# A change to a kernel

A Trainium2 kernel in raw Bass. Each change is traced through the code before it is run; then its result is given, and at the end why.

## The inputs

From the reference program:

~~~python
D_MODEL = 1024
BATCH = 1
SEQ = 256
DEPTH = 2
A_HEADS = 4
A_KEY_DIM = 128
A_VAL_DIM = 128
A_KEY_WIDTH = A_HEADS * A_KEY_DIM
A_WIDTH = A_HEADS * A_VAL_DIM
HGRN_CHUNK = 64
B_WIDTH = D_MODEL - A_WIDTH
B_BLOCKS = 8
B_BLOCK_DIM = B_WIDTH // B_BLOCKS
B_CONV = 4
RG_C = 8.0
C_HEADS = 16
C_HEAD_DIM = D_MODEL // C_HEADS
Q_BLOCK = 128
D_FF = 2816
FFN_CONV = 3
EPS = 1e-6
N_EVEN = (DEPTH + 1) // 2
N_ODD = DEPTH // 2
EVEN_SIZES = (A_KEY_WIDTH, A_KEY_WIDTH, A_WIDTH, A_WIDTH, B_WIDTH, B_WIDTH)
EVEN_IN = sum(EVEN_SIZES)
ODD_SIZES = (D_MODEL, D_MODEL, D_MODEL, C_HEADS)
ODD_IN = sum(ODD_SIZES)
CTX_LEN = 256
GRID_W = 64
NORM_EPS = 1e-6
HY_WIDTH = 1024
HY_SHORT = 3
HY_EMB = 33
HY_BANDS = (HY_EMB - 1) // 2
HY_HIDDEN = 64
HY_TARGET = 1e-2
HY_SHORT_DECAY_PCT = 0.3
HY_LONG_DECAY_PCT = 1.5
ATT_HEADS = 8
ATT_KV_HEADS = 2
HEAD_DIM = 128
ATT_WIDTH = ATT_HEADS * HEAD_DIM
ROPE_THETA = 10000.0
EVEN_MIX = HY_WIDTH + ATT_WIDTH
EVEN_IN_2 = sum(EVEN_SPLITS)
ML_V = 256
def setup_inputs(seed=0):
    out = dict(first_inputs(seed))
    for name, value in second_inputs(seed + 1).items():
        if name != "x":
            out[name + "_2"] = value
    return out
def setup_inputs(seed=0):
    import zlib
    import numpy as np
    out = dict(_drawn_inputs(seed))
    spreads = {}
    factors = {'hgrn_lb_logits': 8.0,
     'rg_ba': 8.0,
     'rg_bx': 8.0,
     'ffn_conv_b': 4.518,
     'b_mod_2': 2.692,
     'g_pre_2': 5.813,
     'g_post_2': 7.382,
     'e_conv_b_2': 8.0,
     'e_filt_freq_2': 8.0,
     'e_q_norm_2': 8.0,
     'e_k_norm_2': 8.0,
     'o_conv_b_2': 200.0,
     'o_head_norm_2': 139.481}
    for name, (base, spread) in spreads.items():
        noise = np.random.default_rng([zlib.crc32(name.encode()), seed]).standard_normal(out[name].shape)
        drawn = base * np.exp(spread * noise) if base else spread * noise
        out[name] = jnp.asarray(drawn.astype(out[name].dtype))
    for name, factor in factors.items():
        out[name] = (out[name] * factor).astype(out[name].dtype)
    return out
~~~

## The kernel

This version passes the check below. Parts that the changes do not touch are left out, as marked.

~~~python
from contextlib import ExitStack
import itertools
import math
import numpy as np
import concourse.bass as bass
from concourse import mybir
F32 = mybir.dt.float32
F32R = mybir.dt.float32r
ALU = mybir.AluOpType
ACT = mybir.ActivationFunctionType
AXX = mybir.AxisListType.X
EPS = 1e-6
# ... lines 13 to 25 left out
    at, out = 0, {}
# ... lines 27 to 33 left out
    at, out = 0, {}
# ... lines 35 to 48 left out
    def at(self, *name):
        return self.sem, self.value.get(name, 0)
# ... lines 51 to 56 left out
    def wait_ge(self, sem, value):
        if value > self.waited.get(sem.name, 0):
            self.waited[sem.name] = value
            self.e.wait_ge(sem, value)
# ... lines 61 to 90 left out
    def free(self, eng, *name):
        self.freed.setdefault(name, {})[eng.mine.sem.name] = eng.last()
class Stream:
    def __init__(self):
        self.plan, self.split, self.first, self.last = [], [], {}, {}
# ... lines 96 to 105 left out
    def begin(self, *label):
        self.first[label] = len(self.plan) // TPC
    def end(self, *label):
        self.last[label] = (len(self.plan) - 1) // TPC
    def opens(self, *label):
        return self.first.get(label, 0)
# ... lines 112 to 136 left out
class Kernel:
    def __init__(self, nc, ctx, dram):
# ... lines 139 to 150 left out
        self.PSUM = [ctx.enter_context(nc.psum_tensor(f"PS{i}", [128, 512], F32)) for i in range(8)]
        self.PE, self.ACT = Signal(sem("pe_done")), Signal(sem("act_done"))
        self.DVE, self.POOL = Signal(sem("dve_done")), Signal(sem("pool_done"))
# ... lines 154 to 173 left out
        self.ps = Ring([b[:, :] for b in self.PSUM])
# ... lines 175 to 180 left out
        self.gained = Ring(tmp[0:2])
# ... lines 182 to 184 left out
        self.rings = [self.beside, self.over, self.at2, self.ps, self.sq, self.vv, self.junk, self.rb, self.shifted, self.gained,
# ... lines 186 to 224 left out
def cast_to(k, act, c):
    while k.cast <= min(c, len(k.ws.split) - 1):
        i = k.cast
        if k.ws.split[i]:
            act.wait_ge(k.s_w[i % RAW], 16 * (i // RAW + 1))
            act.wait_ge(*k.PE.at("weights", before(k, i)))
            act.e.copy(k.WH[:, i % SPL, :], k.RAWB[:, i % RAW, :]).then_inc(*act.done("wh", i))
        k.cast += 1
def rest_to(k, dve, c):
    while k.rest <= min(c, len(k.ws.split) - 1):
        i = k.rest
        if k.ws.split[i] and i != pools_chunk(k):
            rest_of(k, dve, i)
        k.rest += 1
def rest_of(k, eng, i):
    eng.wait_ge(*k.ACT.at("wh", i))
    eng.wait_ge(*k.PE.at("weights", before(k, i)))
    eng.e.tensor_tensor(k.WL[:, i % SPL, :], k.RAWB[:, i % RAW, :], k.WH[:, i % SPL, :].bitcast(F32),
                        ALU.subtract).then_inc(*eng.done("wl", i))
def pools_chunk(k):
    return k.ws.opens("odd2", "gate", 0)
def rest_done(k, i):
    return (k.POOL if i == pools_chunk(k) else k.DVE).at("wl", i)
def before(k, i):
    return max((x for x in range(i % SPL, i - SPL + 1, SPL) if k.ws.split[x]), default=None)
def weights(k, pe, split, name, kk, m, n=1):
    c, sl, ends = k.ws.tile(split, name, kk, m, n)
    if split:
        pe.wait_ge(*k.ACT.at("wh", c))
        pe.wait_ge(*rest_done(k, c))
        return (k.WH[:, c % SPL, sl], k.WL[:, c % SPL, sl]), c if ends else None
    pe.wait_ge(k.s_w[c % RAW], 16 * (c // RAW + 1))
    return k.RAWB[:, c % RAW, sl], c if ends else None
def three(pe, o, w, x, first, last):
    (wh, wl), (xh, xl) = w, x
    pe.e.matmul(o, wh, xh, start=first, stop=False)
    pe.e.matmul(o, wh, xl, start=False, stop=False)
    return pe.e.matmul(o, wl, xh, start=False, stop=last)
def project(k, pe, label, name, m, rhs, N, ready):
    k.ws.begin(*label)
    b = k.ps.take(pe, *label)[:, 0:N]
    for n, i in enumerate(TURNS):
        w, end = weights(k, pe, True, name, i, m)
        for sem, value in ready(i):
            pe.wait_ge(sem, value)
        mm = three(pe, b, w, rhs(i), n == 0, n == 7)
        if end is not None or n == 7:
            mm.then_inc(*pe.done())
        if end is not None:
            pe.mark("weights", end)
    pe.mark(*label)
    k.ws.end(*label)
def project_tokens(k, pe, label, name, kt, m, lhs, nb, width, ready, k0=0):
    k.ws.begin(*label, 0)
    b = [k.ps.take(pe, *label, n) for n in range(nb)]
    for i in range(kt):
        w, end = weights(k, pe, True, name, k0 + i, m, width // 128)
        for sem, value in ready(i):
            pe.wait_ge(sem, value)
        for n in range(nb):
            mm = three(pe, b[n][:, 0:width], lhs(i, n), w, i == 0, i == kt - 1)
            if i == kt - 1 or (end is not None and n == nb - 1):
                mm.then_inc(*pe.done())
            if i == kt - 1:
                pe.mark(*label, n)
        if end is not None:
            pe.mark("weights", end)
    k.ws.end(*label, 0)
def operand(hl, k0=0):
    return lambda i: (hl[0][:, k0 + i, :], hl[1][:, k0 + i, :])
def blocks(hl):
    return lambda i, n: tuple(v[:, i, n * 128:n * 128 + 128] for v in hl)
STAGES = ["even", "ffn0", "fox", "ffn1", "even2", "odd2"]
def stat(k, s, kind, tb):
    a = 5 * (((STAGES.index(s) % 2) * 2 + "op".index(kind)) * 4 + tb)
    return [k.NS[:, a + i:a + i + 1] for i in range(5)]
def half(h):
    return slice(512 * h, 512 * h + 512)
def squares_act(k, act, s, kind, tb, h, src):
    junk = k.junk.take(act, s, kind, tb, h)
    act.e.activation(junk, src, ACT.Square, scale=1.0 / 32, accum_out=stat(k, s, kind, tb)[h]).then_inc(
        *act.done(s, kind, tb, "ss", h))
    k.junk.free(act, s, kind, tb, h)
def squares_dve(k, dve, s, tb):
    x = k.X[:, tb, half(1)]
    junk = k.gained.take(dve, s, "p", tb)
    dve.wait_ge(*dve.last())
    dve.e.tensor_tensor_reduce(junk, x, x, 1.0, 1024 * EPS, ALU.mult, ALU.add, stat(k, s, "p", tb)[1]).then_inc(
# ... lines 313 to 319 stand in the diff
        return c0, c1, 1.0 / 1024, k.ACT.at(s, kind, tb, "ss", 0), k.DVE.at(s, kind, tb, "ss", 1)
    return v, c1, 1.0, k.DVE.at(s, kind, tb, "v"), k.ACT.at(s, kind, tb, "ss", 1)
def mean_dve(k, dve, s, kind, tb):
    c0, c1, v, r, w = stat(k, s, kind, tb)
    if not squared_by_dve(s, kind, tb):
        dve.wait_ge(*k.ACT.at(s, kind, tb, "ss", 0))
        dve.e.tensor_scalar(v, c0, EPS, None, ALU.add).then_inc(*dve.done(s, kind, tb, "v"))
def root_act(k, act, s, kind, tb):
    first, second, scale, first_in, second_in = mean_parts(k, s, kind, tb)
    r = stat(k, s, kind, tb)[3]
    act.wait_ge(k.s_cs, 16)
    act.wait_ge(*first_in)
    act.wait_ge(*second_in)
    act.e.activation(r, second, ACT.Ln, bias=first, scale=scale).then_inc(*act.done())
    act.wait_ge(*act.last())
    act.e.activation(r, r, ACT.Exp, bias=k.c_half, scale=-0.5).then_inc(*act.done(s, kind, tb, "r0"))
NEG_ROOT2 = -math.sqrt(2.0)
def root_dve(k, dve, s, kind, tb):
    first, second, scale, first_in, second_in = mean_parts(k, s, kind, tb)
    r, w = stat(k, s, kind, tb)[3:5]
    dve.wait_ge(*first_in)
    dve.wait_ge(*second_in)
    dve.e.scalar_tensor_tensor(w, second, scale, first, ALU.mult, ALU.add).then_inc(*dve.done())
    dve.wait_ge(*dve.last())
    dve.wait_ge(*k.ACT.at(s, kind, tb, "r0"))
    dve.e.scalar_tensor_tensor(w, w, r, r, ALU.mult, ALU.mult).then_inc(*dve.done())
    dve.wait_ge(*dve.last())
    dve.e.scalar_tensor_tensor(r, w, 1.5, r, ALU.subtract, ALU.mult).then_inc(*dve.done(s, kind, tb, "r"))
def gained_dve(k, dve, s, tb, h, src, gain):
    t = k.gained.take(dve, s, tb, h)
    dve.e.scalar_tensor_tensor(t, src, NEG_ROOT2, gain, ALU.mult, ALU.mult).then_inc(*dve.done(s, "gained", tb, h))
def residual_dve(k, dve, s, tb, h):
    x = k.X[:, tb, half(h)]
    dve.wait_ge(*k.DVE.at(s, "o", tb, "r"))
    dve.wait_ge(*k.DVE.at(s, "gained", tb, h))
    dve.e.scalar_tensor_tensor(x, k.gained.of(s, tb, h), stat(k, s, "o", tb)[3], x, ALU.mult, ALU.add).then_inc(
        *dve.done(s, "x", tb, h))
    k.gained.free(dve, s, tb, h)
def x_ready(k, eng, prev, tb, h):
    if prev is None:
        eng.wait_ge(k.s_x[tb], 16)
    else:
        eng.wait_ge(*k.DVE.at(prev, "x", tb, h))
def diagonal_dve(k, dve, s, tb, dg):
    dve.wait_ge(k.s_cs, 16)
    dve.wait_ge(*k.DVE.at(s, "p", tb, "r"))
    dve.e.tensor_scalar(dg, k.ident, stat(k, s, "p", tb)[3], NEG_ROOT2, ALU.mult, ALU.mult).then_inc(*dve.done(s, "diag", "p", tb))
def turn_pe(k, pe, s, q, i, n, dg, take=True):
    b = k.ps.take(pe, s, "turned", q, i) if take else k.ps.of(s, "turned", q, i)
    pe.wait_ge(*k.DVE.at(s, "diag", "p", 2 * q + n))
    for j in range(2):
        c = 128 * (2 * i + j)
        t = pe.e.matmul(b[:, 256 * j + 128 * n:256 * j + 128 * n + 128], k.X[:, 2 * q + n, c:c + 128], dg, start=True, stop=True)
    t.then_inc(*pe.done(s, "turned", q, i, n))
def high_act(k, act, s, q, j, hi, gain, shift=None):
    i, c = j // 2, 256 * (j % 2)
    if shift is None:
        act.wait_ge(k.s_ng, 16)
        act.wait_ge(*k.PE.at(s, "turned", q, i, 1))
        if j % 2:
            act.wait_ge(*k.DVE.at(s, "hl", q, j - 1))
        act.e.activation(hi, k.ps.of(s, "turned", q, i)[:, c:c + 256], ACT.Identity, scale=gain).then_inc(
            *act.done(s, "hh", q, j))
    else:
        act.wait_ge(*k.DVE.at(s, "shifted", q, j))
        act.e.activation(hi, k.whole(s, q).of(s, q, j), ACT.Copy).then_inc(*act.done(s, "hh", q, j))
def low_dve(k, dve, s, q, j, hi, lo, gain):
    i, c = j // 2, 256 * (j % 2)
    dve.wait_ge(k.s_ng, 16)
    dve.wait_ge(*k.ACT.at(s, "hh", q, j))
    dve.e.scalar_tensor_tensor(lo, k.ps.of(s, "turned", q, i)[:, c:c + 256], gain, hi.bitcast(F32), ALU.mult,
                               ALU.subtract).then_inc(*dve.done(s, "hl", q, j))
    if j % 2:
        k.ps.free(dve, s, "turned", q, i)
def whole_dve(k, dve, s, q, j, gain, shift):
    i, c = j // 2, 256 * (j % 2)
    x = k.whole(s, q).take(dve, s, q, j)
    dve.wait_ge(*k.PE.at(s, "turned", q, i, 1))
    dve.e.tensor_scalar(x, k.ps.of(s, "turned", q, i)[:, c:c + 256], gain, shift, ALU.mult, ALU.add).then_inc(
        *dve.done(s, "shifted", q, j))
    if j % 2:
        k.ps.free(dve, s, "turned", q, i)
def low_of_whole(k, eng, s, q, j, hi, lo):
    eng.wait_ge(*k.ACT.at(s, "hh", q, j))
    eng.e.tensor_tensor(lo, k.whole(s, q).of(s, q, j), hi.bitcast(F32), ALU.subtract).then_inc(*eng.done(s, "hl", q, j))
    k.whole(s, q).free(eng, s, q, j)
def high_shifted_act(k, act, s, q, j, hi, gain, shift):
    i, c = j // 2, 256 * (j % 2)
    act.wait_ge(*k.PE.at(s, "turned", q, i, 1))
    if j % 2:
        act.wait_ge(*k.DVE.at(s, "hl", q, j - 1))
    act.e.activation(hi, k.ps.of(s, "turned", q, i)[:, c:c + 256], ACT.Identity, bias=shift, scale=gain).then_inc(
        *act.done(s, "hh", q, j))
    x = k.over.take(act, s, q, j)
    act.wait_ge(*act.last())
    act.e.activation(x, hi.bitcast(F32), ACT.Identity, bias=shift, scale=-1.0).then_inc(*act.done(s, "over", q, j))
def low_shifted_dve(k, dve, s, q, j, lo, gain):
    i, c = j // 2, 256 * (j % 2)
    dve.wait_ge(*k.ACT.at(s, "over", q, j))
    dve.e.scalar_tensor_tensor(lo, k.ps.of(s, "turned", q, i)[:, c:c + 256], gain, k.over.of(s, q, j), ALU.mult,
                               ALU.add).then_inc(*dve.done(s, "hl", q, j))
    k.over.free(dve, s, q, j)
    if j % 2:
        k.ps.free(dve, s, "turned", q, i)
def normed_ready(k, s, qs=(0,), low=None):
    return lambda i: [w for q in qs for w in (k.ACT.at(s, "hh", q, i), (low(k, q, i) if low else k.DVE).at(s, "hl", q, i))]
TURNS = [0, 2, 4, 6, 1, 3, 5, 7]
LAST = [2, 3, 0, 1]
MOD_BANKS = [(0, 1), (2,), (3, 4), (5,), (6, 7), (8, 9), (10,), (11,)]
SEAM_BANKS = {"ffn0": (0, 1), "fox": (2, 3), "ffn1": (4,), "even2": (5,)}
SIDE = {1: (7168, 11008, 4096, 3072), 2: (-2, -3, 12032, 1024), 4: (0, 1024, 2048, 3072), 5: (4096, 5120, 6144, 7168),
        7: (3328, 12544, -2, -3), 9: (4096, 5120, 6144, 12544)}
class Seam:
    def __init__(self, s, t, gain, shift=None, diag=None, hh=None, q=0):
        self.s, self.t, self.gain, self.shift, self.diag, self.hh, self.q = s, t, gain, shift, diag, hh, q
    def opens(self, k):
        return k.ws.opens(self.t, *{"even": ("f", 0), "fox": ("fc",), "even2": ("x1", 0), "odd2": ("gate", 0)}.get(
            self.t, ("up", 0)))
    def high(self, j):
        return self.hh[0][:, j, 256 * self.q:256 * self.q + 256]
    def low(self, j):
        return self.hh[1][:, j, 256 * self.q:256 * self.q + 256]
def seam_act(k, act, m):
    first, second = 2 * m.q, 2 * m.q + 1
# ... lines 444 to 449 stand in the diff
    if m.s:
        put_out(first, 0)
        put_out(first, 1)
        root_act(k, act, m.s, "o", first)
# ... lines 454 to 464 stand in the diff
        for tb in (first, second):
            taken_in(tb, 0)
# ... lines 467 to 473 stand in the diff
            else:
                high_act(k, act, m.t, m.q, j, m.high(j), m.gain(j), m.shift and m.shift(j))
            if n == 3:
                cast_to(k, act, m.opens(k) + 1)
# ... lines 478 to 484 stand in the diff
        dve.wait_ge(k.s_gain, 32 * gain)
        mean_dve(k, dve, m.s, "o", first)
        gained(first, 0)
        gained(first, 1)
# ... lines 489 to 504 stand in the diff
        if m.t:
            squares_dve(k, dve, m.t, second)
    elif m.t:
        mean_dve(k, dve, m.t, "p", first)
        root_dve(k, dve, m.t, "p", first)
        diagonal_dve(k, dve, m.t, first, m.diag[0])
    if m.t:
        mean_dve(k, dve, m.t, "p", second)
        root_dve(k, dve, m.t, "p", second)
        diagonal_dve(k, dve, m.t, second, m.diag[1])
        rest_to(k, dve, m.opens(k))
        for n, j in enumerate(TURNS):
            if m.shift and n % 2:
                i = TURNS[n - 1]
                whole_dve(k, dve, m.t, m.q, j, m.gain(j), m.shift(j))
# ... lines 520 to 526 stand in the diff
def seam_pool(k, pool, m):
    for j in TURNS[1::2] if m.shift else ():
        low_of_whole(k, pool, m.t, m.q, j, m.high(j), m.low(j))
def seam_pe(k, pe, m):
    banks = SEAM_BANKS.get(m.t, ()) if m.s else ()
    chunks = [4 * g + i for b in banks for g in MOD_BANKS[b] for i in range(4)]
    for n in range(2):
        for u in chunks[6:] if n else chunks[:6]:
            mod_pe(k, pe, u)
        for i in range(4):
            turn_pe(k, pe, m.t, m.q, i, n, m.diag[n], n == 0)
    if banks:
        for h in range(2):
            k.ps.drop(m.s, "out", 1, h)
def out_pe(k, pe, s, name, ks, kt, lhs, ready, tile=lambda i: i):
    if ks[0] == 0:
        for tb in range(2):
            for h in range(2):
                k.ps.hold(pe, s, "out", tb, h)
    late = []
    for i in ks:
        if i < kt - 3:
            k.ws.begin(s, "out", i)
            w, c = weights(k, pe, True, name, tile(i), 0, 8)
            k.ws.end(s, "out", i)
            for sem, value in ready(i):
                pe.wait_ge(sem, value)
            for tb in range(2):
                for h in range(2):
                    mm = three(pe, k.ps.of(s, "out", tb, h), lhs(i, tb), (w[0][:, half(h)], w[1][:, half(h)]), i == 0, False)
            mm.then_inc(*pe.done("weights", c))
        else:
            late.append(i)
    for tb in range(2 if late else 0):
        for h, i in [(h, i) for h in range(2) for i in late] if tb else [(h, i) for i in late for h in range(2)]:
            if (tb, h) == (0, 0):
                k.ws.begin(s, "out", i)
                w, c = weights(k, pe, True, name, tile(i), 0, 8)
                k.ws.end(s, "out", i)
                k.late[i] = w, c
                for sem, value in ready(i):
                    pe.wait_ge(sem, value)
            w, c = k.late[i]
            mm = three(pe, k.ps.of(s, "out", tb, h), lhs(i, tb), (w[0][:, half(h)], w[1][:, half(h)]), i == 0, i == kt - 1)
            if (tb, h) == (1, 1):
                mm.then_inc(*pe.done("weights", c))
            elif i == kt - 1:
                mm.then_inc(*pe.done())
            if i == kt - 1:
                pe.mark(s, "out", tb, h)
                if tb == 0:
                    k.ps.drop(s, "out", tb, h)
    if late:
        k.ws.end(s, "out")
def out_ahead(k, eng, s, ks, split):
    for i in ks:
        split(k, eng, min(k.ws.chunk(s, "out", i) + 2, k.ws.chunk(s, "out")))
def rstd_act(k, act, s, N, n, loaded=False):
    r, b = k.rb.take(act, s, "r")[:, 0:N], k.ps.of(s, "ss")[:, 0:N]
    if not loaded:
        act.e.preload_act_table_set(LNEXP)
    act.wait_ge(*k.PE.at(s, "ss"))
    act.e.activation(r, b, ACT.Ln, bias=k.c_eps, scale=1.0 / n).then_inc(*act.done(s, "ln"))
    act.wait_ge(*act.last())
    act.e.activation(r, r, ACT.Exp, scale=-0.5).then_inc(*act.done(s, "r0"))
def rstd_dve(k, dve, s, N, n):
    v, r, b = k.vv.take(dve, s, "v")[:, 0:N], k.rb.of(s, "r")[:, 0:N], k.ps.of(s, "ss")[:, 0:N]
    dve.wait_ge(*k.ACT.at(s, "ln"))
    dve.e.tensor_scalar(v, b, 1.0 / n, EPS, ALU.mult, ALU.add).then_inc(*dve.done())
    k.ps.free(dve, s, "ss")
    dve.wait_ge(*k.ACT.at(s, "r0"))
    dve.wait_ge(*dve.last())
    dve.e.scalar_tensor_tensor(v, v, -0.5, r, ALU.mult, ALU.mult).then_inc(*dve.done())
    dve.wait_ge(*dve.last())
    dve.e.tensor_tensor(v, v, r, ALU.mult).then_inc(*dve.done())
    dve.wait_ge(*dve.last())
    dve.e.scalar_tensor_tensor(r, v, 1.5, r, ALU.add, ALU.mult).then_inc(*dve.done(s, "r"))
    k.vv.free(dve, s, "v")
def square_sum_pe(k, pe, s, nb, N):
    b = k.ps.take(pe, s, "ss")[:, 0:N]
# ... lines 607 to 611 left out
    pe.mark(s, "ss")
# ... lines 613 to 618 left out
    bank, p = mod_bank(g)
# ... lines 620 to 695 left out
def seams(k):
# ... lines 697 to 703 left out
    def shift(l, q):
        return lambda j: k.mod(l, j, q)
    return {"even": Seam(None, "even", gain(0), None, diag(4096, 5120), hh),
# ... lines 707 to 709 left out
            "even2": Seam("ffn1", "even2", gain2(0, 0), shift(0, 0), diag(11392, 12416), hh2),
            "ctx": Seam(None, "even2", gain2(0, 1), shift(0, 1), diag(11392, 12416), hh2, 1),
            "odd2": [Seam("even2", "odd2", gain2(1, q), shift(1, q), diag(*((8192, 9216), (4096, 5120))[q]), hh2, q) for q in range(2)],
            "end": Seam("odd2", None, None)}
# ... lines 714 to 724 left out
def head_root_act(k, act, s):
    b, act_ = k.ps.of(s, "ss")[:, 0:256], act.e.activation
    r, q = k.rb.take(act, s, "r")[:, 0:256], k.vv.take(act, s, "v")[:, 0:256]
    act.wait_ge(*k.PE.at(s, "ss"))
# ... lines 729 to 733 left out
def head_root_dve(k, dve, s):
    r, q, b = k.rb.of(s, "r")[:, 0:256], k.vv.of(s, "v")[:, 0:256], k.ps.of(s, "ss")[:, 0:256]
    dve.wait_ge(*k.ACT.at(s, "r0"))
    dve.e.scalar_tensor_tensor(q, b, 128 * EPS, q, ALU.add, ALU.mult).then_inc(*dve.done())
    k.ps.free(dve, s, "ss")
# ... lines 739 to 752 left out
        self.R, self.I = (k.X[:, 2 + i, :].rearrange("p (j t) -> p j t", j=4) for i in range(2))
# ... lines 754 to 810 left out
    for kind in "fxq":
# ... lines 812 to 820 left out
    for kind in "gy":
# ... lines 822 to 826 left out
    for kind, n, p in EVEN_STEPS:
# ... lines 828 to 832 left out
def even_act(k, act):
# ... lines 834 to 836 left out
    cast_to(k, act, k.ws.opens(s, "f", 0) + 2)
# ... lines 838 to 844 left out
    def first(kind, h):
# ... lines 846 to 857 left out
    for h in range(4):
        act_(L.F[:, h, :], first("f", h), ACT.Sigmoid).then_inc(*act.done(s, "f", h))
        k.ps.free(act, s, "f", h)
    for h in range(4):
        act_(L.XF[:, h, :], first("x", h), ACT.Identity, bias=k.P("rcb", h),
             scale=k.P("rcw", 12 + h)).then_inc(*act.done(s, "xf", h))
    for h in range(4):
        act_(L.Q[:, h, :], first("q", h), ACT.Sigmoid).then_inc(*act.done(s, "q", h))
# ... lines 866 to 876 left out
    for h in range(4):
        act_(L.G[:, h, :], first("g", h), ACT.Tanh, scale=0.5).then_inc(*act.done(s, "g", h))
# ... lines 879 to 892 left out
    v0 = k.ws.opens(s, "v", 0)
    cast_to(k, act, v0 + 2)
    for j in range(4):
        act_(L.YG[:, j, :], first("y", j), ACT.Gelu_apprx_tanh).then_inc(*act.done(s, "gelu", j))
# ... lines 897 to 913 left out
    for kind, h, p in EVEN_STEPS:
# ... lines 915 to 954 left out
def even_dve(k, dve):
# ... lines 956 to 959 left out
    rest_to(k, dve, k.ws.opens(s, "f", 0) + 2)
# ... lines 961 to 1037 left out
    v0 = k.ws.opens(s, "v", 0)
# ... lines 1039 to 1072 left out
    for kind, h, p in EVEN_STEPS:
# ... lines 1074 to 1143 left out
def ffn_pe(k, pe, l):
# ... lines 1145 to 1153 left out
    for j in range(22):
        for m in (j, j + 22):
            project(k, pe, (s, "up", m), f"ffn_up{l}", m, operand(L.HH), 256, ready)
        banks = SEAM_BANKS[s]
# ... lines 1158 to 1179 left out
def ffn_act(k, act, l):
# ... lines 1181 to 1185 left out
    for j, p in FFN_STEPS:
        if p == 0:
# ... lines 1188 to 1203 left out
            elif ffn_ctx(l, j) is not None:
                m = seams(k)["ctx"]
                for i in (2 * ffn_ctx(l, j), 2 * ffn_ctx(l, j) + 1):
                    high_act(k, act, m.t, 1, i, m.high(i), m.gain(i), m.shift(i))
# ... lines 1208 to 1247 left out
def ffn_dve(k, dve, l):
    L, v = Ffn(k, l), dve.e
    s = L.s
    for j, p in FFN_STEPS:
        if p == 0:
# ... lines 1253 to 1261 left out
            if j < len(SEAM_BANKS[s]):
                mod_turn_dve(k, dve, SEAM_BANKS[s][j])
# ... lines 1264 to 1276 left out
            elif ffn_ctx(l, j) is not None:
                m = seams(k)["ctx"]
                for i in (2 * ffn_ctx(l, j), 2 * ffn_ctx(l, j) + 1):
                    whole_dve(k, dve, m.t, 1, i, m.gain(i), m.shift(i))
# ... lines 1281 to 1338 left out
def fox_pe(k, pe):
# ... lines 1340 to 1343 left out
    for c in range(2):
        mod_turn_pe(k, pe, SEAM_BANKS[s][c])
        project_tokens(k, pe, (s, "v", c), "odd_w_in", 8, 16 + 4 * c, blocks(L.HH), 2, 512, ready)
        k.ps.drop("mod", SEAM_BANKS[s][c])
# ... lines 1348 to 1443 left out
def fox_dve(k, dve):
# ... lines 1445 to 1457 left out
    for c in range(2):
        mod_turn_dve(k, dve, SEAM_BANKS[s][c])
        c0 = k.ws.opens(s, "v", c, 0)
# ... lines 1461 to 1485 left out
                v.tensor_tensor_reduce(x, k.ps.of(s, "S", h, qb)[:, 0:end], L.MASK[:, 256 - end:256], 1.0, 3e38, ALU.add,
                                       ALU.min, nm).then_inc(*dve.done(s, "max", h, qb))
# ... lines 1488 to 1566 left out
        kind, i, p = steps[n]
# ... lines 1568 to 1707 left out
    act.e.activation(x, k.ps.of(s, kind, j), ACT.Tanh, scale=0.5).then_inc(*act.done(s, kind, j))
# ... lines 1709 to 1734 left out
    for tb in range(2):
# ... lines 1736 to 1744 left out
    for tb in range(2):
# ... lines 1746 to 1750 left out
    for tb in range(2):
# ... lines 1752 to 1755 left out
def even2_pe(k, pe):
# ... lines 1757 to 1760 left out
    for kind, j in CONV_STEPS:
        q, c = SPEC_UNITS[j % 4]
        if kind == "p":
            project(k, pe, (s, "x1", j), "e_w_in", 8 + j, rhs, 512, ready)
            if j == 0:
                mod_turn_pe(k, pe, SEAM_BANKS[s][0])
            project(k, pe, (s, "cv", j), "e_w_in", 16 + j, rhs, 512, ready)
            if j == 0:
                k.ps.drop("mod", SEAM_BANKS[s][0])
# ... lines 1770 to 1798 left out
    for kind, i, p in ATT_STEPS:
        if kind in "kq" and p == 0:
            project(k, pe, (s, kind, i), "e_w_in", {"k": 40, "q": 32}[kind] + i, rhs, 512, ready)
        elif kind == "q" and p == 1:
# ... lines 1803 to 1806 left out
            b = k.ps.take(pe, s, "q", i, "ss")
# ... lines 1808 to 1811 left out
            mm.then_inc(*pe.done(s, "q", i, "ss"))
# ... lines 1813 to 1820 left out
        elif kind in "kq":
# ... lines 1822 to 1906 left out
def square_sum_pe_at2(k, pe, s, N):
    b = k.ps.take(pe, s, "ss")[:, 0:N]
    pe.wait_ge(*k.ACT.at(s, "sq"))
    pe.e.matmul(b, k.ones, k.at2.of(s, "sq")[:, 0:N], start=True, stop=True).then_inc(*pe.done(s, "ss"))
    k.at2.free(pe, s, "sq")
def even2_act(k, act):
    L, s, act_ = Even2(k), "even2", act.e.activation
    for kind, j in CONV_STEPS:
# ... lines 1915 to 1936 left out
    for kind, i, p in ATT_STEPS:
# ... lines 1938 to 2016 left out
    lat, ctx = seams(k)["odd2"]
# ... lines 2018 to 2020 left out
    def taken_in(tb, h):
        x_ready(k, act, s, tb, h)
        squares_act(k, act, "odd2", "p", tb, h, k.X[:, tb, half(h)])
    def high(m, j):
        high_act(k, act, m.t, m.q, j, m.high(j), m.gain(j), m.shift(j))
    for tb in LAST:
# ... lines 2027 to 2029 left out
    taken_in(2, 0)
    mixed(3, 1)
    root_act(k, act, s, "o", 3)
    taken_in(2, 1)
    root_act(k, act, "odd2", "p", 2)
    taken_in(3, 0)
    root_act(k, act, "odd2", "p", 3)
    cast_to(k, act, ctx.opens(k))
    mixed(0, 1)
    for i, j in enumerate(TURNS):
        high(ctx, j)
        if i == 1:
            cast_to(k, act, ctx.opens(k) + 1)
# ... lines 2043 to 2046 left out
        elif i == 4:
            cast_to(k, act, ctx.opens(k) + 2)
    for tb in (0, 1):
        taken_in(tb, 0)
        taken_in(tb, 1)
        root_act(k, act, "odd2", "p", tb)
    for j in TURNS:
        high_shifted_act(k, act, "odd2", 0, j, lat.high(j), lat.gain(j), lat.shift(j))
    cast_to(k, act, k.ws.opens("odd2", "v", 0, 0))
def tokens_ahead(k, eng, label, split):
    for c in range(k.ws.opens(*label, 0), k.ws.chunk(*label, 0) + 1):
        split(k, eng, c + 2)
def even2_dve(k, dve):
    L, s, v = Even2(k), "even2", dve.e
    for kind, j in CONV_STEPS:
        q, c = SPEC_UNITS[j % 4]
        if kind == "p":
# ... lines 2064 to 2066 left out
            if j == 0:
                mod_turn_dve(k, dve, SEAM_BANKS[s][0])
# ... lines 2069 to 2114 left out
    for kind, i, p in ATT_STEPS:
        if kind in "kq":
            dst = (L.KR if kind == "k" else L.Q)[:, i, :]
        if kind in "kq" and p == 0:
            rest_to(k, dve, k.ws.chunk(s, kind, i) + 2)
        elif kind == "q" and p == 1:
            w, t, r = query_columns(k, i)
            dve.wait_ge(*k.PE.at(s, "q", i, "ss"))
            v.tensor_scalar(w, k.ps.of(s, "q", i, "ss")[:, 0:8].rearrange("p (n c) -> p n c", c=2)[:, :, 0], 128 * EPS, None,
                            ALU.add).then_inc(*dve.done(s, "q", i, "w"))
            k.ps.free(dve, s, "q", i, "ss")
# ... lines 2126 to 2178 left out
                v.tensor_reduce(nm, k.ps.of(s, "S", i, qb)[:, 0:128 * nk], AXX, ALU.max, negate=True).then_inc(*dve.done())
# ... lines 2180 to 2229 left out
    def gained(tb, h):
        dve.wait_ge(*k.ACT.at(s, "o", tb, "ss", h))
        dve.wait_ge(*k.DVE.at(s, "mix", tb, h))
        v.tensor_tensor(L.MIX[:, tb, half(h)], L.MIX[:, tb, half(h)], L.GP[tb // 2][:, half(h)], ALU.mult).then_inc(
            *dve.done(s, "gained", tb, h))
    def residual(tb, h):
        x = k.X[:, tb, half(h)]
        dve.wait_ge(*k.DVE.at(s, "o", tb, "r"))
        dve.wait_ge(*(k.POOL if tb < 2 else k.DVE).at(s, "gained", tb, h))
        v.scalar_tensor_tensor(x, L.MIX[:, tb, half(h)], stat(k, s, "o", tb)[3], x, ALU.mult, ALU.add).then_inc(
            *dve.done(s, "x", tb, h))
    for tb in LAST:
# ... lines 2242 to 2244 left out
    lat, ctx = seams(k)["odd2"]
    def turned_by(tb):
        root_dve(k, dve, "odd2", "p", tb)
        diagonal_dve(k, dve, "odd2", tb, (lat, ctx)[tb // 2].diag[tb % 2])
    for tb in (2, 3):
        mean_dve(k, dve, s, "o", tb)
        gained(tb, 0)
    mix(2, 1)
    gained(2, 1)
# ... lines 2254 to 2257 left out
    mean_dve(k, dve, "odd2", "p", 2)
    gained(3, 1)
# ... lines 2260 to 2262 left out
    squares_dve(k, dve, "odd2", 3)
    turned_by(2)
    mean_dve(k, dve, "odd2", "p", 3)
# ... lines 2266 to 2268 left out
    for i, j in enumerate(TURNS):
        whole_dve(k, dve, "odd2", 1, j, ctx.gain(j), ctx.shift(j))
# ... lines 2271 to 2273 left out
        elif i == 3:
            rest_to(k, dve, ctx.opens(k) + 1)
        elif i == 5:
            rest_to(k, dve, ctx.opens(k) + 2)
    for tb in (0, 1):
# ... lines 2279 to 2281 left out
    for tb in (0, 1):
        mean_dve(k, dve, "odd2", "p", tb)
        turned_by(tb)
    for j in TURNS:
        low_shifted_dve(k, dve, "odd2", 0, j, lat.low(j), lat.gain(j))
    rest_to(k, dve, k.ws.opens("odd2", "v", 0, 0))
    mod_row_dve(k, dve, 7)
def even2_pool(k, pool):
    L, s = Even2(k), "even2"
    for kind, j in CONV_STEPS:
# ... lines 2292 to 2302 left out
    for kind, i, p in ATT_STEPS:
# ... lines 2304 to 2307 left out
    lat, ctx = seams(k)["odd2"]
    def gained(tb, h):
        x = L.MIX[:, tb, half(h)]
        pool.wait_ge(*k.ACT.at("gaterow", 0, tb // 2))
        pool.wait_ge(*k.ACT.at(s, "o", tb, "ss", h))
        pool.wait_ge(*k.DVE.at(s, "mix", tb, h))
        pool.e.tensor_tensor(x, x, L.GP[tb // 2][:, half(h)], ALU.mult).then_inc(*pool.done(s, "gained", tb, h))
    for tb in (0, 1):
        gained(tb, 0)
    if k.ws.split:
        rest_of(k, pool, pools_chunk(k))
    for i, j in enumerate(TURNS):
        low_of_whole(k, pool, "odd2", 1, j, ctx.high(j), ctx.low(j))
        if i == 3:
            gained(0, 1)
        elif i == 5:
            gained(1, 1)
# ... lines 2325 to 2351 left out
def row_act(k, act, h, d):
    L, s = Odd2(k), "odd2"
# ... lines 2354 to 2375 left out
    for kind, h, m in EARLY:
# ... lines 2377 to 2380 left out
        for kind, h, m in EARLY:
# ... lines 2382 to 2386 left out
    for kind, h, m in EARLY:
# ... lines 2388 to 2392 left out
        for kind, h, m in EARLY:
# ... lines 2394 to 2401 left out
def odd2_pe(k, pe):
    L, s = Odd2(k), "odd2"
# ... lines 2404 to 2493 left out
def odd2_act(k, act):
    L, s, act_ = Odd2(k), "odd2", act.e.activation
# ... lines 2496 to 2502 left out
    cast_to(k, act, k.ws.opens(s, "v", 0, 0) + 1)
# ... lines 2504 to 2526 left out
    for kind, h in AHEAD:
# ... lines 2528 to 2559 left out
    for h, p in ODD2_STEPS:
# ... lines 2561 to 2572 left out
        elif p == 1:
            if h == 1:
                cast_to(k, act, k.ws.opens(s, "o", 0, 0) + 2)
# ... lines 2576 to 2606 left out
        elif p == 6:
            if j < 2:
                cast_to(k, act, k.ws.chunk(s, "v", j + 2, 0) + 2)
            ss, v, w, r, c = norm_columns(k, j)
            for qb in range(2):
                for hh in range(2):
                    junk = L.junk.take(act, j, hh, qb)
                    act.wait_ge(*k.DVE.at(s, "ho", j, qb))
                    act_(junk, L.HS[j % 2][:, qb, 256 * hh:256 * hh + 256], ACT.Square, scale=0.5,
                         accum_out=ss[:, 2 * hh + qb:2 * hh + qb + 1]).then_inc(*act.done(s, "ss", j))
# ... lines 2617 to 2636 left out
def odd2_dve(k, dve):
    L, s, v = Odd2(k), "odd2", dve.e
# ... lines 2639 to 2685 left out
    slow, c0 = gates(), k.ws.opens(s, "v", 0, 0)
# ... lines 2687 to 2694 left out
    for kind, h in AHEAD:
# ... lines 2696 to 2729 left out
    for h, p in ODD2_STEPS:
# ... lines 2731 to 2740 left out
        elif p == 1:
            if h == 1:
                rest_to(k, dve, k.ws.opens(s, "o", 0, 0) + 2)
# ... lines 2744 to 2769 left out
        elif p == 6:
# ... lines 2771 to 2778 left out
            ss, va, w, r, c = norm_columns(k, j)
            dve.wait_ge(*k.ACT.at(s, "ss", j))
            v.tensor_scalar(va, ss, 1.0 / 256, None, ALU.mult).then_inc(*dve.done(s, "v", j))
            v.tensor_scalar(w, ss, 1.0 / 256, EPS, ALU.mult, ALU.add).then_inc(*dve.done(s, "w", j))
# ... lines 2783 to 2810 left out
def odd2_pool(k, pool):
    L, s = Odd2(k), "odd2"
# ... lines 2813 to 2851 left out
def side_loads(k):
    out, s = {}, "even"
    o = k.ws.opens(s, "out", 0)
# ... lines 2855 to 2864 left out
    for g, n in itertools.product((4, 5), range(4)):
        ask(k.ws.opens("ffn0", "up", 0) + 10 + 5 * (4 * (g - 4) + n), g, n, k.PE.at("modgroup", 2))
    for n in range(4):
        ask(k.ws.opens("fox", "fc") + 8 + 4 * n, 7, n, k.PE.at("modgroup", 5))
        ask(k.ws.chunk("ffn1", "up", 36) + 8 + 3 * n, 9, n, k.PE.at("modgroup", 7), k.DVE.at("even2", "sides", 1, 1))
    return out
def sp_program(k, e):
# ... lines 2872 to 2874 left out
    for n, first in enumerate((("ffn0", "up", 0), ("fox", "fc"), ("ffn1", "up", 0))):
        gains[k.ws.opens(*first) + 6] = n + 1
# ... lines 2877 to 2879 left out
    side, context = side_loads(k), k.ws.opens("ffn1", "up", 0) + 8
# ... lines 2881 to 2910 left out
    for tb in range(2):
        for h in range(2):
            x_ready(k, sp, "odd2", tb, h)
# ... lines 2914 to 3068 left out
~~~

## The check

Each version is built for the chip and then run in the instruction-level simulator with its race detector on. The run must end, and the outputs must be finite and agree with the reference within bounds. A version can fail by a data race, a semaphore race, a deadlock, NaN or inf, wrong values, a read of memory that it has not written, or a refusal by the build. The simulator fills memory that was never written with NaN and refuses most reads of bytes that still belong to an earlier tile.

## Change 1, to the kernel above

~~~diff
--- before.py
+++ after.py
@@ -313,7 +313,7 @@
         *dve.done(s, "p", tb, "ss", 1))
     k.gained.free(dve, s, "p", tb)
 def squared_by_dve(s, kind, tb):
-    return kind == "p" and (tb == 3 if s == "odd2" else s in SEAM_BANKS and tb < 2)
+    return kind == "p" and (tb == 3 if s == "odd2" else s in SEAM_BANKS and tb == 1)
 def mean_parts(k, s, kind, tb):
     c0, c1, v, r, w = stat(k, s, kind, tb)
     if squared_by_dve(s, kind, tb):
@@ -444,6 +444,7 @@
     def put_out(tb, h):
         act.wait_ge(*k.PE.at(m.s, "out", tb, h))
         squares_act(k, act, m.s, "o", tb, h, k.ps.of(m.s, "out", tb, h))
+        k.ps.free(act, m.s, "out", tb, h)
     def taken_in(tb, h):
         x_ready(k, act, m.s, tb, h)
         squares_act(k, act, m.t, "p", tb, h, k.X[:, tb, half(h)])
@@ -454,11 +455,11 @@
         put_out(second, 0)
         if m.t:
             taken_in(first, 0)
+            taken_in(first, 1)
             root_act(k, act, m.t, "p", first)
         put_out(second, 1)
         root_act(k, act, m.s, "o", second)
         if m.t:
-            cast_to(k, act, m.opens(k))
             taken_in(second, 0)
             root_act(k, act, m.t, "p", second)
     else:
@@ -467,7 +468,7 @@
             taken_in(tb, 1)
             root_act(k, act, m.t, "p", tb)
     if m.t:
-        cast_to(k, act, m.opens(k) + (not m.shift))
+        cast_to(k, act, m.opens(k))
         for n, j in enumerate(TURNS):
             if m.shift and n % 2 == 0:
                 high_shifted_act(k, act, m.t, m.q, j, m.high(j), m.gain(j), m.shift(j))
@@ -478,7 +479,7 @@
 def seam_dve(k, dve, m, gain=0, rows=None):
     first, second = 2 * m.q, 2 * m.q + 1
     def gained(tb, h):
-        dve.wait_ge(*k.ACT.at(m.s, "o", tb, "ss", h))
+        dve.wait_ge(*k.PE.at(m.s, "out", tb, h))
         gained_dve(k, dve, m.s, tb, h, k.ps.of(m.s, "out", tb, h), rows[h] if rows else k.T[4 + h][:, :])
         k.ps.free(dve, m.s, "out", tb, h)
     if m.s:
@@ -489,16 +490,14 @@
         root_dve(k, dve, m.s, "o", first)
         residual_dve(k, dve, m.s, first, 0)
         residual_dve(k, dve, m.s, first, 1)
-        if m.t:
-            squares_dve(k, dve, m.t, first)
         mean_dve(k, dve, m.s, "o", second)
+        gained(second, 0)
         if m.t:
             mean_dve(k, dve, m.t, "p", first)
-        gained(second, 0)
+        gained(second, 1)
         if m.t:
             root_dve(k, dve, m.t, "p", first)
             diagonal_dve(k, dve, m.t, first, m.diag[0])
-        gained(second, 1)
         root_dve(k, dve, m.s, "o", second)
         residual_dve(k, dve, m.s, second, 0)
         residual_dve(k, dve, m.s, second, 1)
@@ -520,7 +519,7 @@
                 low_shifted_dve(k, dve, m.t, m.q, i, m.low(i), m.gain(i))
             elif not m.shift:
                 low_dve(k, dve, m.t, m.q, j, m.high(j), m.low(j), m.gain(j))
-            if n == (3 if m.shift else 7):
+            if n == (3 if m.shift else 5):
                 rest_to(k, dve, m.opens(k) + 1)
         for b in SEAM_BANKS[m.t] if m.s else ():
             mod_row_dve(k, dve, b)
~~~

### Trace

1. The hunks, in order.
- `squared_by_dve`: for seams in `SEAM_BANKS` only tb 1 is squared by DVE; tb 0 leaves it.
- `put_out`: adds `k.ps.free(act, m.s, "out", tb, h)`, an ACT entry on the output PSUM bank.
- `seam_act`: adds `taken_in(first, 1)` and drops an early `cast_to(k, act, m.opens(k))`.
- `seam_act`: the later cast reaches `m.opens(k)` only, no longer one chunk further.
- `seam_dve.gained`: the wait on ACT `"ss"` becomes a wait on PE `"out"`.
- `seam_dve` body: drops `squares_dve(first)` and moves both `gained(second, ...)` calls.
- `rest_to(... + 1)` moves from n 7 to n 5 where there is no shift.

2. Statistics for tb 0. With `squared_by_dve` false, `mean_parts` returns `v, c1, 1.0`, waiting on DVE `"v"` and ACT `"ss", 1`. Who writes c1? The added `taken_in(first, 1)` runs `squares_act(..., 1, ...)`, which marks `"ss", 1` on ACT. Who writes v? `mean_dve(k, dve, m.t, "p", first)` no longer skips its body: it waits for ACT `"ss", 0` and writes `c0 + EPS`. The scale 1/32 squared gives 1/1024, so v + c1 is the mean plus EPS. The values are right.

3. tb 1 and tb 2, 3. For a seam with q 0 and `m.t` in `SEAM_BANKS`, second is 1, still squared by DVE through `squares_dve(k, dve, m.t, second)`; ACT does only `taken_in(second, 0)`. The odd2 rule is unchanged, and its squares are called in `even2_dve`, which the diff leaves alone. The two sides agree.

4. Does the new order lock ACT and DVE?
- ACT: put_out(0,0), put_out(0,1), root o 0, put_out(1,0), taken_in(0,0), taken_in(0,1), root p 0, put_out(1,1), root o 1.
- DVE: mean o 0, gained(0,0), gained(0,1), root o 0, residuals 0, mean o 1, gained(1,0), mean p 0, gained(1,1), root p 0.
- ACT's root p 0 needs DVE `"v"` of p 0, which comes after gained(1,0) and needs only ACT `"ss"` of o 1 h 0 and p 0 h 0. Both are earlier on ACT.
- DVE's gained(1,1) needs only PE. No cycle.

5. The gained ring has two slots, `tmp[0:2]`. gained(0,0) and gained(0,1) fill them; residuals 0 free both before gained(1,0) and gained(1,1). Residuals 1 free them before `squares_dve(second)` takes one. The removed `squares_dve(first)` took and freed one slot, so its loss strands nothing.

6. Casts. DVE's `rest_to(k, dve, m.opens(k))` waits for `"wh"` of that chunk. ACT now casts it after root p second, whose inputs DVE produces before reaching rest_to. At n 5 DVE asks for opens + 1; ACT casts that at n 3, after the high part of j 6, which depends on PE only. Nothing waits backwards.

7. Life of the output bank. DVE previously freed after waiting for ACT, so one free covered both readers. Now the readers are independent; does the bank return too soon? `free` stores under `[eng.mine.sem.name]`, so ACT and DVE each keep an entry, and put_out adds ACT's. The body of `take` is not printed, but the entries are kept side by side. Overwriting by PE is not the suspicion to follow.

8. Concurrent reading of the output bank. Each `"out", tb, h` is one PSUM tensor `[128, 512]` F32, 2048 bytes per partition: a whole bank. ACT reads it in `squares_act(..., k.ps.of(m.s, "out", tb, h))`; DVE reads the same 128 × 512 as `src` in `gained_dve`. The Trainium skill's PSUM page says that two different engines on one bank and quadrant at once raise a collision, ScalarE read with VectorE read included. So an order is needed though neither writes.

9. Is an order left for (0,0)? `mean_dve(k, dve, m.s, "o", first)` waits for ACT `"o", tb, "ss", 0` just before, and waits hold back everything later on DVE's queue. Ordered. For (1,0), `mean_dve(k, dve, m.s, "o", second)` does the same. Ordered.

10. For (0,1): DVE waits for PE `"out", 0, 1` alone. ACT's put_out(0,1) waits for that same signal. DVE's last knowledge of ACT is `"ss"` of h 0; ACT knows nothing of DVE here before root o 0. After `"ss", 0` ACT starts its 512-column Square at once, while DVE does a one-column add and gained(0,0), then gained(0,1). No wait orders the two reads of this bank in either direction.

11. For (1,1): ACT's put_out follows root p 0, so it follows DVE's `"v"` of p 0; DVE's gained(1,1) comes directly after that `"v"`. ACT's two short activations and DVE's read run side by side; again no edge orders gained(1,1) against the Square.

12. Does the passing code treat two reads as a conflict? `high_act` has `if j % 2: act.wait_ge(*k.DVE.at(s, "hl", q, j - 1))`. It writes a different `hi` slice from j − 1, so no data asks for that wait; it keeps ACT off the bank whose other half DVE is reading. In the shifted seam, neighbouring trips use banks j//2 = 0 and 1, apart as well. The removed wait on `"ss"` served the same end.

13. Weighing. Values, ring slots and casts close. The unordered ACT and DVE reads of banks (0,1) and (1,1) do not, and the first is met in the first seam with an `m.s`, then again in each later one, `"end"` included. The forecast is a PSUM bank conflict reported by the race detector. The remaining doubt is whether the detector counts read against read when the timing happens to separate them.

Verdict before the run: it fails with a data race (chance of passing: 20 in 100).

### Result

The version failed with a data race.

~~~text
PsumBankConflict: PSUM bank conflict (core 0): DVE READ(PS7) and the earlier Activation READ(PS7) both use PSUM bank 7, partitions 0-31, and nothing orders them: the earlier instruction is Activation instruction #168 and engine DVE is only synchronized with Activation instructions through #167.
Prior Instruction I-9660 : ACT Activation wait:S[pe_done]>=76 out=[dt.float32@TMP3_set:[[512, 128], [1, 512]], dt.float32@NS_set+1:[[80, 128], [1, 1]]] in=[dt.float32@PS7_set:[[512, 128], [1, 512]], 0, 0.03125, 0] func=ActivationFunctionType.Square  update:S[act_done]++1
Current Instruction I-12605 : DVE TensorScalarPtr wait:S[pe_done]>=76 out=[dt.float32@TMP1_set:[[512, 128], [1, 512]]] in=[dt.float32@PS7_set:[[512, 128], [1, 512]], -1.4142135623730951, dt.float32@TMP5_set:[[512, 128], [1, 512]]] op0=AluOpType.mult reverse0=False op1=AluOpType.mult reverse1=False apply_transpose=False is_tensor_scalar_addr=False is_scalar_tensor_tensor=True is_tensor_tensor_scan=False negate_second_output=False  update:S[dve_done]++1
~~~

## Trying a fix

Step 10 found this fault. ACT #168 is the Square of put_out(0,1) reading PS7; DVE's read into TMP1, the second gained slot, is gained(0,1). Both wait for pe_done>=76 only, and DVE knows ACT through #167. Step 11's (1,1) needs the same order.

~~~diff
--- before.py
+++ after.py
@@ -480,5 +480,5 @@
     first, second = 2 * m.q, 2 * m.q + 1
     def gained(tb, h):
-        dve.wait_ge(*k.PE.at(m.s, "out", tb, h))
+        dve.wait_ge(*k.ACT.at(m.s, "o", tb, "ss", h))
         gained_dve(k, dve, m.s, tb, h, k.ps.of(m.s, "out", tb, h), rows[h] if rows else k.T[4 + h][:, :])
         k.ps.free(dve, m.s, "out", tb, h)
~~~

Waiting for ACT "ss" puts each DVE read after the Square, which itself follows PE "out". The new risk is a cycle at gained(1,1): ACT's put_out(1,1) follows root p 0, which needs DVE "v" of p 0, and mean p 0 now stands before gained(1,1). So nothing waits backwards. The changed squares, casts and the extra free stay; a fault in them that the stopped run hid, in left-out code, is the remaining doubt. Chance of passing: 90 in 100.

The patched version passed the check.

The pass confirms that one restored wait cures the fault and that the new call order does not deadlock. What the wait gives up is the overlap of ACT's Square with DVE's read of the same bank, which is the hazard itself. The free added to `put_out` stays, though DVE's free now follows both reads. The other hunks were not tested alone, and the patched version was not run on a chip.

## Why change 1 failed

The deciding rule comes from the message and the Trainium skill's PSUM page: two engines may not use one bank in the same partitions with nothing ordering them, read against read included. Before the change, the wait of `gained` on ACT's `"ss"` of the same half protected these lines.

A run on a chip could go wrong: the page measures ScalarE and VectorE reads of one bank and quadrant raising `PSUM_COLLISION`, status 1004, with mostly wrong data, if the reads overlap. Not run on a chip.

The trace in hindsight. The forecast was right. Step 10 decided it, and the result settles the doubt in step 13: the detector counts read against read. Step 13's "each later one" says too much: the "odd2" seams also have an `m.s`, and the printed `even2_dve` and `even2_pool` serve them with their own `gained`, which multiplies `L.MIX`. Step 1's "no longer one chunk further" holds only for a seam without a shift: with `m.shift` set, the old bound `m.opens(k) + (not m.shift)` was already `m.opens(k)`. Step 7 left open the body of `take`, which is not printed; step 12's account of `high_act` is an inference about intent, and its last sentence is borne out by the repair. The second pair, (1,1) in step 11, follows from the code but is not in the message, which names one pair only; the patched version does not have it, since its `gained` waits for ACT's `"ss"` of the same half.

To carry over. When a wait on one reader of a PSUM bank is replaced by a wait on the bank's writer, check that some other wait still orders the two reading engines for every half: the check reports two engines' unordered reads of one bank in the same partitions as a conflict.
